# A change to a kernel

A Trainium2 kernel in Tile for eight cores. Each change is traced through the code before it is run; then its result is given, and at the end why.

## The inputs

From the reference program:

~~~python
D_MODEL = 1024
BATCH = 1
SEQ = 2048
DEPTH = 1
N_MIXERS = 4
EXPAND = 2
EXP_WIDTH = EXPAND * D_MODEL
CHUNK = 128
GM_HEADS = 8
GM_HEAD_DIM = EXP_WIDTH // GM_HEADS
CONV_WIDTH = 31
SHORT_CONV_WIDTH = 3
POOL_WINDOWS = (2, 4, 8, 16)
POOL_GROUP = EXP_WIDTH // len(POOL_WINDOWS)
EPS = 1e-6
N_GM = (DEPTH + 3) // N_MIXERS
N_CV = (DEPTH + 2) // N_MIXERS
N_SC = (DEPTH + 1) // N_MIXERS
N_PL = DEPTH // N_MIXERS
kernel_name = "hybrid_interleaved_conv_pool_gmlp_encoder"
_first_inputs = setup_float32
_narrow_inputs = setup_float32
~~~

The reference program's inputs, by name, type and shape, before any split over the cores:

~~~text
x: bfloat16 [1, 2048, 1024]
c: bfloat16 [1, 1024]
norm_g: bfloat16 [1, 1024]
ada_w: bfloat16 [1, 1024, 3072]
ada_b: bfloat16 [1, 3072]
gm_w_in: bfloat16 [1, 1024, 6144]
gm_ln_g: bfloat16 [1, 2048]
gm_ln_b: bfloat16 [1, 2048]
gm_sp_w: bfloat16 [1, 8, 128, 128]
gm_sp_b: bfloat16 [1, 8, 128]
gm_w_out: bfloat16 [1, 2048, 1024]
cv_w_in: bfloat16 [0, 1024, 6144]
cv_dw_w: bfloat16 [0, 31, 2048]
cv_dw_b: bfloat16 [0, 2048]
cv_ln_g: bfloat16 [0, 2048]
cv_ln_b: bfloat16 [0, 2048]
cv_w_out: bfloat16 [0, 2048, 1024]
sc_w_in: bfloat16 [0, 1024, 8192]
sc_conv_w: bfloat16 [0, 3, 2048]
sc_w_out: bfloat16 [0, 2048, 1024]
pl_w_in: bfloat16 [0, 1024, 4096]
pl_w: bfloat16 [0, 4, 512, 512]
pl_b: bfloat16 [0, 4, 512]
pl_scale: bfloat16 [0, 2048]
pl_w_out: bfloat16 [0, 2048, 1024]
final_g: bfloat16 [1024]
~~~

## The kernel

This version passes the check below.

~~~python
import concourse.bass as bass
from concourse import mybir
from concourse.libnrt import PhysicalAddress
from concourse.masks import make_identity
from concourse.replica_groups import get_dma_mask_from_physical, logical_to_physical_core_id
BF = mybir.dt.bfloat16
F32 = mybir.dt.float32
ACT = mybir.ActivationFunctionType
ALU = mybir.AluOpType
ENG = mybir.EngineType
ALL8 = ("core_a", "core_b", "hbm")
EPS = 1e-6
R = 32
G = 128 // R
N = 1024 // G
NP = 256 // R
def input_shard_spec():
    return {"x": (None, ALL8, None)}
def kernel(tc, ins, outs):
    nc = tc.nc
    out = outs[0]
    out2 = out[0] if len(out.shape) == 3 else out
    x = ins["x"][0]
    w_in = ins["gm_w_in"][0]
    w_out = ins["gm_w_out"][0]
    sp_w = ins["gm_sp_w"][0]
    ada_w = ins["ada_w"][0].rearrange("(k p) n -> p k n", p=128)
    ada_b = ins["ada_b"].rearrange("o (k p) -> (o k) p", p=128)
    def rows128(name):
        return ins[name].rearrange("o (k p) -> (o k) p", p=128)
    with (
        tc.sbuf_pool(name="cst", bufs=1) as cst,
        tc.sbuf_pool(name="wts", bufs=1) as wts,
        tc.sbuf_pool(name="act", bufs=1) as act,
        tc.sbuf_pool(name="tmp", bufs=3) as tmp,
        tc.psum_pool(name="ps", bufs=1) as ps,
        tc.manual_schedule(engines={ENG.PE, ENG.DVE, ENG.Activation, ENG.Pool, ENG.SP}),
    ):
        nc.scalar.preload_act_table(ACT.Silu)
        x_sb = [cst.tile([128, 1024], BF, name=f"x{t}", tag=f"x{t}") for t in range(2)]
        nc.sync.dma_start(out=x_sb[0][:], in_=x[0:128, :])
        nc.sync.dma_start(out=x_sb[1][:, 0:768], in_=x[128:256, 0:768])
        crow = cst.tile([8, 128], BF, name="crow")
        nc.sync.dma_start(out=crow[:], in_=rows128("c"))
        vec = cst.tile([32, 128], BF, name="vec")
        vec_ln = cst.tile([32, 128], BF, name="vec_ln")
        nc.gpsimd.dma_start(out=vec[8:32, :], in_=ada_b)
        nc.gpsimd.dma_start(out=vec[0:8, :], in_=rows128("norm_g"))
        nc.gpsimd.dma_start(out=vec_ln[0:16, :], in_=rows128("gm_ln_g"))
        nc.sync.dma_start(out=vec_ln[16:32, :], in_=rows128("gm_ln_b"))
        pid_sp = nc.sync.partition_id()
        pid = nc.scalar.partition_id()
        ada_sb = [cst.tile([128, 6 - 4 * i, 256], BF, name=f"ada{i}") for i in range(2)]
        for i in range(2):
            nc.scalar.dma_start(
                out=ada_sb[i][:], in_=ada_w[:, i * 6:6 + i * 2, bass.ds(pid * 256, 256)]
            )
        nc.scalar.dma_start(out=x_sb[1][:, 768:1024], in_=x[128:256, 768:1024])
        warm = cst.tile([128, 512], BF, name="warm")
        nc.vector.memset(warm[:], 0.0)
        mhalf = cst.tile([128, 2], F32, name="mhalf")
        nc.vector.memset(mhalf[:], -0.5)
        ones = cst.tile([128, 128], BF, name="ones")
        nc.vector.memset(ones[:], 1.0)
        epst = cst.tile([128, 1], F32, name="epst")
        nc.vector.memset(epst[:], EPS)
        ident = cst.tile([128, 128], BF, name="ident")
        make_identity(nc, ident[:])
        pid_dve = nc.vector.partition_id()
        mul = cst.tile([128, 16], F32, name="mul")
        nc.vector.memset(mul[:, 0:8], 1.0)
        flag = cst.tile([128, 8], F32, name="flag")
        nc.vector.memset(flag[:, 0:4], 0.0)
        nc.vector.memset(flag[:, 4:8], 1.0)
        sel = cst.tile([32, 2], BF, name="sel")
        nc.vector.tensor_copy(out=sel[:], in_=ident[0:32, bass.ds(pid_dve * 2 + 8, 2)])
        w4_ks = ((0, 1), (2,), (3,), (4, 5), (6, 7))
        w4 = [wts.tile([128, len(ks), 512], BF, name=f"w4_{i}") for i, ks in enumerate(w4_ks)]
        w4_k = {k: w4[i][:, n, :] for i, ks in enumerate(w4_ks) for n, k in enumerate(ks)}
        w_sb = [
            None if j in (4, 8, 9, 10, 11) else wts.tile([128, 8, 512], BF, name=f"w{j}", tag=f"w{j}")
            for j in range(12)
        ]
        def w_src(j):
            return w_in[:, j * 512:(j + 1) * 512].rearrange("(k p) n -> p k n", p=128)
        spw_sb = cst.tile([128, 4, 256], BF, name="spw_sb", tag="spw")
        for b in range(2):
            nc.sync.dma_start(
                out=spw_sb[b * 64:(b + 1) * 64],
                in_=sp_w[b * 4:(b + 1) * 4].rearrange("h (a two) q -> a h (two q)", two=2),
            )
        def load_w4(i):
            ks = w4_ks[i]
            return nc.sync.dma_start(out=w4[i][:], in_=w_src(4)[:, ks[0]:ks[-1] + 1, :])
        load_w4(0)
        mine = cst.tile([128, 2], F32, name="mine")
        every = cst.tile([128, 8, 2], F32, name="every")
        gmine = cst.tile([128, 1], F32, name="gmine")
        gt = cst.tile([128, 8], BF, name="gt")
        gevery = cst.tile([128, 8, 1], F32, name="gevery")
        rec = [cst.tile([128, 8, N], BF, name=f"rec{q}") for q in range(NP)]
        gv = [act.tile([128, 2048], BF, name=f"gv{t}") for t in range(2)]
        def warmup(n, cols=512):
            for _ in range(n):
                d_ps = ps.tile([128, 512], F32, name="d_ps", tag="mm", bufs=4)
                nc.tensor.matmul(
                    d_ps[:, :cols], lhsT=warm[:, 0:128], rhs=warm[:, :cols], start=True, stop=True
                )
        with tc.collective(
            replica_groups=[list(range(8))], shared_outs=[every[:], gevery[:]], sems=2,
        ) as cc:
            ss = cst.tile([128, 6], F32, name="ss")
            def square_act(t, lo, hi, col):
                nc.scalar.activation(
                    out=gv[0][:, t * 1024 + lo:t * 1024 + hi], in_=x_sb[t][:, lo:hi],
                    func=ACT.Square, scale=1.0 / 32, accum_out=ss[:, col:col + 1],
                )
            def square_dve(t, lo, hi, col):
                nc.vector.scalar_tensor_tensor(
                    gv[1][:, t * 1024 + lo:t * 1024 + hi], x_sb[t][:, lo:hi], 1.0 / 1024,
                    x_sb[t][:, lo:hi], op0=ALU.mult, op1=ALU.mult, accum_out=ss[:, col:col + 1],
                )
            rs = cst.tile([128, 2], F32, name="rs")
            dg = [cst.tile([128, 128], BF, name=f"dg{t}") for t in range(2)]
            square_act(0, 512, 1024, 0)
            square_dve(0, 0, 512, 1)
            square_dve(1, 0, 768, 2)
            nc.vector.scalar_tensor_tensor(
                rs[:, 0:1], ss[:, 0:1], EPS, ss[:, 1:2], op0=ALU.add, op1=ALU.add
            )
            nc.vector.tensor_scalar(ss[:, 4:5], ss[:, 2:3], EPS, None, op0=ALU.add)
            nc.gpsimd.tensor_tensor(rs[:, 0:1], rs[:, 0:1], mhalf[:, 0:1], op=ALU.pow)
            warmup(7)
            ct_ps = ps.tile([128, 8], BF, name="ct_ps", tag="mm", bufs=4)
            nc.tensor.transpose(ct_ps[:], crow[:], ident[0:8, 0:8])
            cact = cst.tile([128, 8], BF, name="cact")
            nc.scalar.activation(out=cact[:], in_=ct_ps[:], func=ACT.Silu)
            vt_ps = ps.tile([128, 32], BF, name="vt_ps", tag="mm", bufs=4)
            nc.tensor.transpose(vt_ps[:], vec[:], ident[0:32, 0:32])
            nc.vector.tensor_copy(out=mul[:, 8:16], in_=vt_ps[:, 0:8])
            cols = cst.tile([128, 32], F32, name="cols")
            nc.vector.tensor_copy(out=cols[:], in_=vt_ps[:])
            mod_ps = ps.tile([128, 2], F32, name="mod_ps", tag="mm", bufs=4)
            nc.tensor.matmul(
                mod_ps[:], lhsT=vec[:], rhs=sel[:], start=True, stop=False, skip_group_check=True
            )
            warmup(2, 384)
            def matvec(half):
                first = None
                for k in range(half * 6, half * 2 + 6):
                    for j in range(2):
                        mm = nc.tensor.matmul(
                            mod_ps[:, j:j + 1],
                            lhsT=ada_sb[k // 6][:, k % 6, j * 128:(j + 1) * 128],
                            rhs=cact[:, k:k + 1], start=False, stop=(k == 7),
                            skip_group_check=True,
                        )
                        first = first or mm
                return first, mm
            nc.vector.tensor_scalar(dg[0][:], ident[:], rs[:, 0:1], None, op0=ALU.mult)
            matvec(0)
            go1, go = matvec(1)
            square_act(1, 768, 1024, 3)
            nc.scalar.preload_act_table(ACT.Gelu_apprx_tanh)
            nc.vector.scalar_tensor_tensor(
                mine[:], mod_ps[:], flag[:, bass.ds(pid_dve, 1)],
                mul[:, bass.ds(pid_dve * 2, 2)], op0=ALU.add, op1=ALU.mult,
            )
            nc.vector.tensor_tensor(rs[:, 1:2], ss[:, 3:4], ss[:, 4:5], op=ALU.add)
            nc.gpsimd.tensor_tensor(rs[:, 1:2], rs[:, 1:2], mhalf[:, 1:2], op=ALU.pow)
            inc = cc.remote_dma_broadcast_einops(
                every[:], mine[:], remote_sem=cc.sems[0], repeat="R p f -> S p R f"
            )
            cc.wait_inc(cc.sems[0], inc, acquire=[every[:]])
            mod = every[:].rearrange("p r f -> p (r f)")
            xt = [
                [ps.tile([128, 4, 128], F32, name="xt", tag=("sp", "acc")[t], bufs=2) for _ in range(2)]
                for t in range(2)
            ]
            def normalise(t):
                for k in (0, 2, 4, 6, 1, 3, 5, 7):
                    nc.tensor.matmul(
                        xt[t][k % 2][:, k // 2, :],
                        lhsT=x_sb[t][:, k * 128:(k + 1) * 128], rhs=dg[t][:], start=True, stop=True,
                    )
            normalise(0)
            spT = cst.tile([128, 8, 128], BF, name="spT")
            st_ps = ps.tile([128, 2, 4, 128], BF, name="st_ps", tag="mm", bufs=4)
            def sp_transpose(ns):
                for n in ns:
                    h, b = n // 2, n % 2
                    nc.tensor.transpose(
                        st_ps[:, b, h, :], spw_sb[:, h, b * 128:(b + 1) * 128], ident[:]
                    )
            lt_ps = ps.tile([128, 32], BF, name="lt_ps", tag="mm", bufs=4)
            nc.tensor.transpose(lt_ps[:], vec_ln[:], ident[0:32, 0:32])
            lcols = cst.tile([128, 32], F32, name="lcols")
            sp_transpose(range(8))
            def gated(inst, after=None):
                tc.add_manual_dep(
                    inst.ins, (after or go).ins.name,
                    mybir.DependencyInfo(mybir.DependencyClass.Sync, mybir.DependencyReason.DATA),
                    reason="short messages go ahead of the bulk loads",
                )
            def load_w(j, half):
                ks = slice(half * 4, half * 4 + 4)
                gated(nc.sync.dma_start(out=w_sb[j][:, ks, :], in_=w_src(j)[:, ks, :]))
            gated(load_w4(1), go1)
            for i in range(2, 5):
                gated(load_w4(i))
            load_w(5, 0)
            load_w(5, 1)
            load_w(6, 0)
            adag = cst.tile([128, 8, 128], BF, name="adag")
            gated(nc.sync.dma_start(out=adag[:], in_=ada_w[:, :, bass.ds(pid_sp * 128 + 2048, 128)]))
            load_w(6, 1)
            load_w(7, 0)
            load_w(7, 1)
            nc.vector.tensor_scalar(dg[1][:], ident[:], rs[:, 1:2], None, op0=ALU.mult)
            scl = mod[:, 8:16]
            hT = [cst.tile([128, 256], BF, name=f"h{k}") for k in range(8)]
            def modulate(t, k):
                dst = hT[k][:, t * 128:(t + 1) * 128]
                src = xt[t][k % 2][:, k // 2, :]
                if k % 2 == 0:
                    nc.vector.tensor_scalar(
                        dst, src, scl[:, k:k + 1], mod[:, k:k + 1], op0=ALU.mult, op1=ALU.add
                    )
                else:
                    nc.scalar.activation(
                        out=dst, in_=src, func=ACT.Identity, scale=scl[:, k:k + 1], bias=mod[:, k:k + 1]
                    )
            normalise(1)
            modulate(0, 0)
            modulate(0, 1)
            v_first = [ps.tile([128, 512], F32, name="v_ps", tag="mm", bufs=4) for t in range(2)]
            def v_mm(v_ps, j, k, t):
                nc.tensor.matmul(
                    v_ps[t][:], lhsT=hT[k][:, t * 128:(t + 1) * 128],
                    rhs=w4_k[k] if j == 0 else w_sb[4 + j][:, k, :],
                    start=(k == 0), stop=(k == 7),
                )
            for k in range(2):
                v_mm(v_first, 0, k, 0)
            for t, k0 in ((1, 0), (0, 2), (1, 2), (0, 4), (1, 4), (0, 6), (1, 6)):
                modulate(t, k0)
                modulate(t, k0 + 1)
            nc.vector.tensor_copy(out=lcols[:], in_=lt_ps[:])
            spT_v = spT[:].rearrange("q (half h) (a two) -> q half h a two", half=2, two=2)
            st_v = st_ps[:].rearrange("q two h (half a) -> q two h half a", half=2)
            for b in range(2):
                for half in range(2):
                    nc.vector.tensor_copy(
                        out=spT_v[:, half, :, :, b], in_=st_v[:, b, :, half, :]
                    )
            A = cst.tile([128, 16, 128], BF, name="A")
            rsum = cst.tile([128, 4, 2], F32, name="rsum")
            rsum_b = cst.tile([128, 4, 2], BF, name="rsum_b")
            rsum_d = tc.dram_tile([128, 8], BF, name="rsum_d")
            spb = cst.tile([128, 1024], BF, name="spb")
            rsb = wts.tile([128, 2, 64, 4, 2], BF, name="rsb", tag="w11")
            def affine(i):
                nc.vector.scalar_tensor_tensor(
                    A[:, i, :].rearrange("p (a two) -> p a two", two=2), rsb[:, i // 8, :, i // 2 % 4, :],
                    lcols[:, 16 + i:17 + i],
                    spb[:, (i // 2) * 128:(i // 2 + 1) * 128].rearrange("p (a two) -> p a two", two=2),
                    op0=ALU.mult, op1=ALU.add,
                )
            gm_done = []
            def gate_products():
                acc = None
                for k in range(8):
                    new = tmp.tile([128, 128], BF if k == 7 else F32, name=f"ga{k}", tag=f"ga{k % 2}", bufs=1)
                    if acc is None:
                        nc.vector.tensor_scalar(
                            new[:], adag[:, k, :], cact[:, k:k + 1], None, op0=ALU.mult)
                    else:
                        nc.vector.scalar_tensor_tensor(
                            new[:], adag[:, k, :], cact[:, k:k + 1], acc[:],
                            op0=ALU.mult, op1=ALU.add)
                    acc = new
                return acc
            def gate_exchange(acc):
                gm_ps = ps.tile([128, 1], F32, name="gm_ps", tag="acc", bufs=2)
                last = nc.tensor.matmul(
                    gm_ps[:], lhsT=acc[:], rhs=ones[:, 0:1], start=True, stop=True)
                gm_done.append(last)
                nc.vector.tensor_tensor(
                    gmine[:], gm_ps[:], cols[:, bass.ds(pid_dve + 24, 1)], op=ALU.add
                )
                inc = cc.remote_dma_broadcast_einops(
                    gevery[:], gmine[:], remote_sem=cc.sems[1], repeat="R p f -> S p R f"
                )
                cc.wait_inc(cc.sems[1], inc, acquire=[gevery[:]])
            pm = cst.tile([128, 128], F32, name="pm")
            pmv = pm[:].rearrange("p (g r) -> p g r", r=R)
            idv = ident[:].rearrange("p (g r) -> p g r", r=R)
            psel = cst.tile([128, R], F32, name="psel")
            nc.gpsimd.tensor_copy(out=psel[:], in_=idv[:, 0, :])
            for g in range(1, G):
                nc.gpsimd.tensor_tensor(psel[:], psel[:], idv[:, g, :], op=ALU.add)
            for g in range(G):
                nc.gpsimd.tensor_copy(out=pmv[:, g, :], in_=psel[:])
            st = [act.tile([128, 4, 6], F32, name=f"st{t}") for t in range(2)]
            vhat = [act.tile([128, 2048], BF, name=f"vh{t}") for t in range(2)]
            rv = act.tile([128, 2], F32, name="rv")
            mv = [act.tile([128, 2], F32, name=f"mv{t}") for t in range(2)]
            for j in range(4):
                if j == 0:
                    v_ps = v_first
                else:
                    v_ps = [ps.tile([128, 512], F32, name="v_ps", tag="mm", bufs=4) for t in range(2)]
                order = [(k, t) for k in range(8) for t in range(2)]
                if j == 0:
                    order[:4] = [(0, 1), (1, 1)]
                for k, t in order:
                    v_mm(v_ps, j, k, t)
                    if j == 2 and (k, t) == (1, 1):
                        nc.sync.dma_start(
                            out=rsum_d[:, :], in_=rsum_b[:].rearrange("a h two -> a (h two)"))
                        for jj in (0, 1):
                            gated(nc.sync.dma_start(out=w_sb[jj][:], in_=w_src(jj)))
                    if j == 3 and (k, t) == (1, 1):
                        gate_exchange(gate_acc)
                        gated(nc.sync.dma_start(
                            out=spb[:],
                            in_=ins["gm_sp_b"].rearrange("o h p -> (o h p)").partition_broadcast(128)))
                        nc.sync.dma_start(
                            out=rsb[:].rearrange("p half a h two -> p (half a h two)"),
                            in_=rsum_d[:, :].rearrange("a x -> (a x)").partition_broadcast(128))
                        for jj in (2, 3):
                            gated(nc.sync.dma_start(out=w_sb[jj][:], in_=w_src(jj)), gm_done[0])
                for t in range(2):
                    sl = slice(j * 512, (j + 1) * 512)
                    nc.scalar.activation(out=gv[t][:, sl], in_=v_ps[t][:], func=ACT.Gelu_apprx_tanh)
                    nc.vector.bn_stats(out=st[t][:, j, :], in_=gv[t][:, sl])
                if j == 1:
                    gate_acc = gate_products()
                if j == 0:
                    nc.vector.tensor_reduce(
                        rsum[:], spw_sb[:].rearrange("a h (two q) -> a h two q", two=2),
                        axis=mybir.AxisListType.X, op=ALU.add,
                    )
                    nc.gpsimd.tensor_copy(out=rsum_b[:], in_=rsum[:])
            for t in range(2):
                nc.vector.bn_aggr(out=mv[t][:], in_=st[t][:].rearrange("p a b -> p (a b)"))
                nc.vector.tensor_scalar(rv[:, t:t + 1], mv[t][:, 1:2], EPS, None, op0=ALU.add)
            nc.gpsimd.tensor_tensor(rv[:], rv[:], mhalf[:], op=ALU.pow)
            nc.gpsimd.tensor_copy(out=gt[:], in_=gevery[:].rearrange("p r o -> p (r o)"))
            for t in range(2):
                nc.vector.tensor_scalar(
                    vhat[t][:], gv[t][:], mv[t][:, 0:1], rv[:, t:t + 1],
                    op0=ALU.subtract, op1=ALU.mult,
                )
        gate_d = tc.dram_tile([8, 128], BF, name="gate_d")
        gate = cst.tile([128, 1024], BF, name="gate")
        def late_loads():
            for jj in range(8, 12):
                w_sb[jj] = wts.tile([128, 8, 512], BF, name=f"w{jj}", tag=f"w{jj}")
                gated(nc.sync.dma_start(out=w_sb[jj][:], in_=w_src(jj)), gm_done[0])
                if jj == 8:
                    nc.sync.dma_start(out=gate_d[:, :].rearrange("r p -> p r"), in_=gt[:])
                if jj == 9:
                    nc.sync.dma_start(
                        out=gate[:],
                        in_=gate_d[:, :].rearrange("r p -> (r p)").partition_broadcast(128))
        wo_sb = []
        fgq = cst.tile([128, N], BF, name="fgq")
        xqh = [
            cst.tile([128, NP // 2, N], BF, name="xq0", tag="x0"),
            cst.tile([128, NP // 2 - 1, N], BF, name="xq1"),
        ]
        def tail_loads():
            for j in range(4):
                w = wts.tile([128, 4, 1024], BF, name=f"wo{j}", tag=f"w{4 + j}")
                src = w_out[j * 512:(j + 1) * 512, :].rearrange("(k p) n -> p k n", p=128)
                for b in range(2):
                    ks = slice(b * 2, b * 2 + 2)
                    gated(nc.sync.dma_start(out=w[:, ks, :], in_=src[:, ks, :]))
                wo_sb.append(w)
            for t in range(2):
                xr = x[t * 128:(t + 1) * 128, :].rearrange("(q r) (g n) -> g r q n", r=R, g=G)
                for g in range(G):
                    pr = slice(g * R, (g + 1) * R)
                    if t == 0:
                        gated(nc.sync.dma_start(
                            out=fgq[pr, :],
                            in_=ins["final_g"][g * N:(g + 1) * N].partition_broadcast(R)))
                    gated(nc.sync.dma_start(
                        out=xqh[t][pr, :, :], in_=xr[g][:, 0:xqh[t].shape[1], :]))
        with tc.collective(
            replica_groups=[list(range(8))],
            shared_outs=[t[:] for t in rec], sems=NP,
        ) as cc:
            uT, uv = {}, {}
            def spatial(i):
                s_ps = ps.tile([128, 2, 128], F32, name="s_ps", tag="sp", bufs=2)
                for n in range(2):
                    nc.tensor.matmul(
                        s_ps[:, n, :], lhsT=vhat[n][:, i * 128:(i + 1) * 128],
                        rhs=spT[:, i // 2, :], start=True, stop=True,
                    )
                vs = tmp.tile([128, 2, 128], BF, name="vs")
                nc.vector.scalar_tensor_tensor(
                    vs[:], s_ps[:], lcols[:, i:i + 1],
                    A[:, i:i + 1, :].to_broadcast([128, 2, 128]), op0=ALU.mult, op1=ALU.add,
                )
                p = act.tile([128, 256], BF, name=f"uv{i}")
                nc.vector.tensor_tensor(
                    p[:], uT.pop(i)[:], vs[:].rearrange("p a b -> p (a b)"), op=ALU.mult
                )
                uv[i] = p
            def proj(i, w, func, dst):
                u_ps = ps.tile([128, 256], F32, name="u_ps", tag="mm", bufs=4)
                c0 = (i % 4) * 128
                for k in range(8):
                    nc.tensor.matmul(
                        u_ps[:], lhsT=w[:, k, c0:c0 + 128], rhs=hT[k][:],
                        start=(k == 0), stop=(k == 7),
                    )
                nc.scalar.activation(out=dst[:], in_=u_ps[:], func=func)
            LAG = 5
            for i in range(16):
                uT[i] = tmp.tile([128, 256], BF, name="uT", bufs=LAG + 2)
                proj(i, w_sb[i // 4], ACT.Gelu_apprx_tanh, uT[i])
                if i == 3:
                    late_loads()
                    tail_loads()
                if i == LAG - 1:
                    affine(0)
                    affine(1)
                if i >= LAG:
                    spatial(i - LAG)
                    for c in (2 * (i - LAG) + 2, 2 * (i - LAG) + 3):
                        if c < 16:
                            affine(c)
            gT = []
            for i in range(16):
                sz = tmp.tile([128, 256], BF, name="sz")
                proj(i, w_sb[8 + i // 4], ACT.Silu, sz)
                if i < LAG:
                    spatial(16 - LAG + i)
                g = uv[i]
                nc.vector.tensor_tensor(g[:], uv[i][:], sz[:], op=ALU.mult)
                gT.append(g)
                for c in {6: (0, 1), 7: (2, 3), 9: (4, 5), 11: (6, 7), 12: (8,), 13: (9, 10),
                          14: (11,), 15: (12, 13, 14, 15)}.get(i, ()):
                    w = wo_sb[c // 4][:, c % 4, :]
                    eng = nc.gpsimd if c in (1, 3, 5, 7, 10, 13) else nc.vector
                    eng.tensor_tensor(w, w, gate[:], op=ALU.mult)
            outv = out2.rearrange("(s q r) (g n) -> q g r s n", s=8, q=NP, g=G)
            nc.scalar.preload_act_table(ACT.Abs_reciprocal_sqrt)
            state = {}
            LAST = NP - 1
            def total_of(q):
                sq = state[q][1]
                tot = ps.tile([128, 1], F32, name="tot", tag="sp", bufs=2)
                for g in range(G):
                    cs = slice(g * R, (g + 1) * R)
                    nc.tensor.matmul(
                        tot[cs, :], lhsT=pm[:, cs], rhs=sq[:], start=True, stop=True,
                        tile_position=(0, g * R),
                    )
                rms = tmp.tile([128, 1], F32, name="rms")
                nc.scalar.activation(
                    out=rms[:], in_=tot[:], func=ACT.Abs_reciprocal_sqrt, scale=1.0 / 1024, bias=epst[:]
                )
                state[q] = (state[q][0], rms)
            def scale_out(q):
                r, rms = state[q]
                rp = tmp.tile([128, 1], F32, name="rp")
                rp = rms
                nc.vector.tensor_scalar(rec[q][:, 0, :], r[:], rp[:], None, op0=ALU.mult)
            o_ps = {}
            def project(q, i):
                if q not in o_ps:
                    tag, bufs = (("acc", 2), ("acc", 2), ("mm", 4))[q % 3]
                    o_ps[q] = ps.tile([128, N], F32, name="o_ps", tag=tag, bufs=bufs)
                    if q == LAST:
                        rows = slice(q * R % 128, q * R % 128 + R)
                        for g in range(G):
                            nc.tensor.matmul(
                                o_ps[q][g * R:(g + 1) * R, :], lhsT=ident[:, rows],
                                rhs=x_sb[1][:, g * N:(g + 1) * N],
                                start=True, stop=False, tile_position=(0, g * R),
                            )
                for g in range(G):
                    nc.tensor.matmul(
                        o_ps[q][g * R:(g + 1) * R, :],
                        lhsT=gT[i][:, q * R:(q + 1) * R],
                        rhs=wo_sb[i // 4][:, i % 4, g * N:(g + 1) * N],
                        start=(i == 0 and q < LAST), stop=(i == 15), tile_position=(0, g * R),
                    )
            for q in range(2):
                for i in range(12):
                    project(q, i)
            done_at = {(2, 7): 0, (2, 13): 1, (LAST, 7): LAST - 1}
            done_at.update({(q, 9): q - 1 for q in range(3, LAST)})
            for q in range(NP):
                for i in range(12 if q < 2 else 0, 16):
                    project(q, i)
                    if (q, i) in done_at:
                        total_of(done_at[q, i])
                        if done_at[q, i] != 1:
                            scale_out(done_at[q, i])
                if q < LAST:
                    r = tmp.tile([128, N], F32, name="r", bufs=2)
                    nc.vector.tensor_tensor(
                        r[:], o_ps[q][:], xqh[q * 2 // NP][:, q % (NP // 2), :], op=ALU.add
                    )
                else:
                    r = o_ps[q]
                if q == 2:
                    scale_out(1)
                sq = tmp.tile([128, 1], F32, name="sq")
                junk2 = tmp.tile([128, N], BF, name="junk2", bufs=1)
                nc.scalar.activation(out=junk2[:], in_=r[:], func=ACT.Square, accum_out=sq[:])
                rf = tmp.tile([128, N], F32, name="rf", bufs=2)
                nc.vector.tensor_tensor(rf[:], r[:], fgq[:], op=ALU.mult)
                state[q] = (rf, sq)
            total_of(NP - 1)
            scale_out(NP - 1)
            for arm in tc.SwitchCoreId([ENG.Pool, ENG.SP], n=256):
                rank = arm.logical % 8
                if rank == 0:
                    cc.wait_entry_barrier(synchronizes=[rec[0][:]])
                    total = sum(
                        get_dma_mask_from_physical(
                            logical_to_physical_core_id(arm.logical + s, arm.node_id_4),
                            arm.pa.phys,
                        ).bit_count()
                        for s in range(1, 8)
                    )
                    for q in range(NP):
                        cc.wait_inc(cc.sems[q], total, acquire=[rec[q][:]])
                        for g in range(G):
                            nc.sync.dma_start(out=outv[q, g], in_=rec[q][g * R:(g + 1) * R, :, :])
                else:
                    tgt = logical_to_physical_core_id(arm.logical - rank, arm.node_id_4)
                    pa = PhysicalAddress.from_phys(tgt)
                    for q in range(NP):
                        cc.remote_dma(
                            rec[q][:, rank, :], rec[q][:, 0, :], remote_sem=cc.sems[q],
                            pid=pa.pnc, routing_id=pa.rid,
                            dma_engine_mask=get_dma_mask_from_physical(arm.pa.phys, tgt),
                        )
~~~

## The check

Each version is built for the chip and then run in the instruction-level simulator with its race detector on. The run must end, and the outputs must be finite and agree with the reference within bounds. A version can fail by a data race, a semaphore race, a deadlock, NaN or inf, wrong values, a read of memory that it has not written, or a refusal by the build. The simulator fills memory that was never written with NaN and refuses most reads of bytes that still belong to an earlier tile. Tile gives a tile its slot at its first write; tiles of one tag take their slots in the order in which the code first writes them, while other ready work may be reordered; a deadlock over slots is found when the kernel is built.

## Change 1, to the kernel above

~~~diff
--- before.py
+++ after.py
@@ -39,7 +39,7 @@
         nc.scalar.preload_act_table(ACT.Silu)
         x_sb = [cst.tile([128, 1024], BF, name=f"x{t}", tag=f"x{t}") for t in range(2)]
         nc.sync.dma_start(out=x_sb[0][:], in_=x[0:128, :])
-        nc.sync.dma_start(out=x_sb[1][:, 0:768], in_=x[128:256, 0:768])
+        nc.sync.dma_start(out=x_sb[1][:, 0:896], in_=x[128:256, 0:896])
         crow = cst.tile([8, 128], BF, name="crow")
         nc.sync.dma_start(out=crow[:], in_=rows128("c"))
         vec = cst.tile([32, 128], BF, name="vec")
@@ -55,7 +55,7 @@
             nc.scalar.dma_start(
                 out=ada_sb[i][:], in_=ada_w[:, i * 6:6 + i * 2, bass.ds(pid * 256, 256)]
             )
-        nc.scalar.dma_start(out=x_sb[1][:, 768:1024], in_=x[128:256, 768:1024])
+        nc.scalar.dma_start(out=x_sb[1][:, 896:1024], in_=x[128:256, 896:1024])
         warm = cst.tile([128, 512], BF, name="warm")
         nc.vector.memset(warm[:], 0.0)
         mhalf = cst.tile([128, 2], F32, name="mhalf")
@@ -124,7 +124,7 @@
             dg = [cst.tile([128, 128], BF, name=f"dg{t}") for t in range(2)]
             square_act(0, 512, 1024, 0)
             square_dve(0, 0, 512, 1)
-            square_dve(1, 0, 768, 2)
+            square_dve(1, 0, 896, 2)
             nc.vector.scalar_tensor_tensor(
                 rs[:, 0:1], ss[:, 0:1], EPS, ss[:, 1:2], op0=ALU.add, op1=ALU.add
             )
@@ -160,16 +160,17 @@
             nc.vector.tensor_scalar(dg[0][:], ident[:], rs[:, 0:1], None, op0=ALU.mult)
             matvec(0)
             go1, go = matvec(1)
-            square_act(1, 768, 1024, 3)
+            square_act(1, 896, 1024, 3)
             nc.scalar.preload_act_table(ACT.Gelu_apprx_tanh)
             nc.vector.scalar_tensor_tensor(
                 mine[:], mod_ps[:], flag[:, bass.ds(pid_dve, 1)],
                 mul[:, bass.ds(pid_dve * 2, 2)], op0=ALU.add, op1=ALU.mult,
             )
-            nc.vector.tensor_tensor(rs[:, 1:2], ss[:, 3:4], ss[:, 4:5], op=ALU.add)
-            nc.gpsimd.tensor_tensor(rs[:, 1:2], rs[:, 1:2], mhalf[:, 1:2], op=ALU.pow)
             inc = cc.remote_dma_broadcast_einops(
                 every[:], mine[:], remote_sem=cc.sems[0], repeat="R p f -> S p R f"
+            )
+            nc.gpsimd.scalar_tensor_tensor(
+                rs[:, 1:2], ss[:, 3:4], ss[:, 4:5], mhalf[:, 1:2], op0=ALU.add, op1=ALU.pow
             )
             cc.wait_inc(cc.sems[0], inc, acquire=[every[:]])
             mod = every[:].rearrange("p r f -> p (r f)")
~~~

### Trace

1. The diff, hunk by hunk.
- Hunk 1: the SP load of `x_sb[1]` widens from columns 0:768 to 0:896. Buffer `x_sb[1]`, tag `x1`.
- Hunk 2: the Activation-queue load of the rest shrinks from 768:1024 to 896:1024.
- Hunk 3: `square_dve(1, 0, 768, 2)` becomes `square_dve(1, 0, 896, 2)`. It reads `x_sb[1]`, writes junk into `gv[1]` and the sum into `ss[:, 2:3]`.
- Hunk 4a: `square_act(1, 768, 1024, 3)` becomes `square_act(1, 896, 1024, 3)`. It writes junk into `gv[0]` and the sum into `ss[:, 3:4]`.
- Hunk 4b: the DVE add into `rs[:, 1:2]` and the Pool pow on it are removed. After the broadcast is issued, one `nc.gpsimd.scalar_tensor_tensor` takes `ss[:, 3:4]`, scalar `ss[:, 4:5]` and `mhalf[:, 1:2]`, with ops add and pow, into `rs[:, 1:2]`.
No PSUM bank, pool tag, tile shape or semaphore count changes.

2. Hunks 1 and 2: do the two loads still cover `x_sb[1]` once? 0:896 is 896 columns and 896:1024 is 128; the sum is 1024 with no overlap. Source slices match destination slices in both. Bytes per partition are 1792 and 256, starting at offsets 0 and 1792, aligned for bf16. The tile is `[128, 1024]` as before. Both DMAs keep 128 partitions outermost, so the shape rules on engine count are unaffected. Covered.

3. Hunk 3 reads. `square_dve(1, 0, 896, 2)` reads `x_sb[1][:, 0:896]`, exactly the bytes of the SP load. It depends on one DMA, as before. Output goes to `gv[1][:, 1024:1920]`; `gv[1]` is `[128, 2048]`, so the end 1920 is in bounds. Is the junk range shared with another writer? `square_dve(0, 0, 512, 1)` writes `gv[1][:, 0:512]` on the same engine; disjoint. Later the Gelu of j=2 writes `gv[1][:, 1024:1536]` and that of j=3 writes 1536:2048. These are cross-engine write-after-write pairs with the DVE junk. Junk 0:768 formerly ended at 1792, so it overlapped the j=3 slice (1536:1792) already; the overlap now reaches 1920, in the same slice. Tile tracks the access history per tile and orders the ACT write after the DVE write. Closed.

4. Hunk 4a. `square_act(1, 896, 1024, 3)` reads `x_sb[1][:, 896:1024]`, the bytes of the Activation-queue load. It writes `gv[0][:, 1920:2048]`, in bounds; the earlier ACT junk is 512:1024 in `gv[0]`. `scale=1.0/32` squared is 1/1024, matching the DVE factor 1/1024. So `ss[:,2]` + `ss[:,3]` is the mean square over 896 + 128 = 1024 columns. The arithmetic holds.

5. Hunk 4b, arithmetic. Before: `ss[:, 4:5]` = `ss[:, 2:3]` + EPS by the DVE `tensor_scalar`; `rs1` = `ss3` + `ss4`; then `rs1 ** mhalf`, with mhalf = -0.5. What does the new form compute? In this kernel `scalar_tensor_tensor(out, in0, scalar, in1, op0, op1)` is used as (in0 op0 scalar) op1 in1: `rs[:, 0:1]` takes `ss[:, 0:1]`, EPS, `ss[:, 1:2]` with add, add; `affine` takes rsb, lcols, spb with mult, add. So the new result is (ss3 + ss4) ** mhalf[:, 1:2] = (mean + EPS) ** -0.5. Operand order for pow is base first, as in the removed `tensor_tensor(rs, rs, mhalf, op=ALU.pow)`. The value is the same, and the base is positive, so no NaN comes from the pow.

6. Legality on Pool. Are the operands in a memory GpSimd may touch? `ss`, `mhalf` and `rs` are all `cst` SBUF tiles, F32. The Trainium skill's GPSIMD page bars only PSUM among memories, and there is no PSUM operand here. Shapes: `rs[:, 1:2]`, `ss[:, 3:4]` and `mhalf[:, 1:2]` are all [128, 1]; the scalar `ss[:, 4:5]` is [128, 1] F32, the pointer-scalar form. All start at partition 0. Is `scalar_tensor_tensor` an instruction that Pool accepts? Every other use in the printed kernel is on `nc.vector`. Pool is shown running `tensor_tensor` with pow, add and mult, and `tensor_copy`. The Trainium skill does not say whether this opcode is available on Pool, nor whether pow is accepted as op1 there. That remains an open risk of a build refusal, resting on no printed line.

7. Who writes each operand before the read? `mhalf` has its memset of the whole `[128, 2]` on DVE early. `ss[:, 4:5]` is written by the DVE `tensor_scalar` in the third group, still present. `ss[:, 3:4]` is written by `square_act(1, 896, 1024, 3)` through `accum_out`, traced earlier than the new instruction. All three writers precede it in trace order, so dependencies are recorded and cross-engine semaphores generated. `rs` column 1 formerly had a DVE writer and then a Pool in-place pass; now one Pool writer.

8. The reader of `rs[:, 1:2]`: `nc.vector.tensor_scalar(dg[1][:], ident[:], rs[:, 1:2], ...)`, traced well after the new instruction. Pool to DVE, a recorded read-after-write. Column 0 has its own reader for `dg[0]`, traced before. The new Pool write touches column 1 only. Nothing reads column 1 between the old place and the new place: `remote_dma_broadcast_einops` takes `every` and `mine`. Closed by the line for `dg[1]`.

9. Order on Pool, since the engine list of `tc.manual_schedule` includes `ENG.Pool`, so program order on that queue matters. The new instruction now stands after the broadcast and before `cc.wait_inc(cc.sems[0], inc, acquire=[every[:]])`. Could it split a pair that must be adjacent? `inc` is returned by the broadcast and used by the wait; the statement between reassigns neither `inc` nor `cc`. The printed lines do not show which engine issues the broadcast or the wait.

10. Deadlock: can the Pool instruction block something it depends on? If the broadcast is issued on Pool, it waits for `mine`, a DVE product of `mod_ps`. The new instruction waits for `ss3` (ACT) and `ss4` (DVE). ACT's `square_act(1, ...)` waits on its queue's DMA of `x_sb[1]` and follows Silu and the earlier square; none of these waits on Pool's new instruction. In the other direction, the broadcast before the change stood behind the pow, waiting for ACT and DVE; now the broadcast goes first. DVE's `mine` no longer has the `rs` add behind it; the next DVE item in code order is the `dg[1]` product, which waits for Pool. Pool waits for DVE only on `ss[:, 4:5]`, issued much earlier. If the wait sits on Pool, the new instruction precedes it and is not held by it. No cycle.

11. Pool neighbours. The preceding compute on Pool is `rs[:, 0:1]` pow, which writes column 0; the new one neither reads nor writes it. The following is `tensor_copy(out=psel[:], in_=idv[:, 0, :])`, unrelated. The skill's warning that consecutive Pool instructions are not a barrier between Q7 cores concerns partitions written by another core; each core here works on its own 16 partitions and reads nothing the previous Pool instruction wrote. The removed in-place chain takes only its DVE-to-Pool wait with it. On DVE the skill warns that a same-engine read-after-write needs a semaphore, and the removed add was the only DVE reader of `ss[:, 4:5]`; the read is now cross-engine.

12. Bytes in flight for later users. `x_sb[0]` gives its slot to `xq0`, tag `x0`; that tag is untouched. `x_sb[1]` stays live through the `q == LAST` matmuls, and its split is only by columns. `normalise(1)` reads `x_sb[1]` in 128-column blocks; k=6 covers 768:896, now from the SP DMA, and k=7 covers 896:1024 from the Activation DMA. Each block depends on its recorded writer. No space grows.

13. Weighing. Sums, coverage, ordering and the two-op arithmetic all close. The riskiest new access is the Pool read of `ss[:, 3:4]` and `ss[:, 4:5]`, closed by `accum_out=ss[:, col:col + 1]` and by the `tensor_scalar` into `ss[:, 4:5]`, both traced before it. The one remaining doubt is whether the build accepts `scalar_tensor_tensor` with add and pow on Pool; no printed line refuses it, and pow and a two-input op are already accepted on that engine. The forecast is a pass, with a build refusal as the main alternative.

Verdict before the run: it passes the check (chance of passing: 71 in 100).

### Result

The version was refused by the build.

~~~text
ValueError: I-249: Engine Pool is invalid for TensorScalarPtr instruction. Must be DVE. A scalar_tensor_tensor runs only on the Vector engine (DVE), and the compiler refuses the program. Use nc.vector.scalar_tensor_tensor
~~~

## Trying a fix

Step 6 named this risk. I-249 refuses the change's `nc.gpsimd.scalar_tensor_tensor`, a TensorScalarPtr instruction that must be DVE. Two `nc.gpsimd.tensor_tensor` calls, add then pow, supply the same value after the broadcast and keep the work on Pool, off `nc.vector`.

~~~diff
--- before.py
+++ after.py
@@ -170,7 +170,6 @@
                 every[:], mine[:], remote_sem=cc.sems[0], repeat="R p f -> S p R f"
             )
-            nc.gpsimd.scalar_tensor_tensor(
-                rs[:, 1:2], ss[:, 3:4], ss[:, 4:5], mhalf[:, 1:2], op0=ALU.add, op1=ALU.pow
-            )
+            nc.gpsimd.tensor_tensor(rs[:, 1:2], ss[:, 3:4], ss[:, 4:5], op=ALU.add)
+            nc.gpsimd.tensor_tensor(rs[:, 1:2], rs[:, 1:2], mhalf[:, 1:2], op=ALU.pow)
             cc.wait_inc(cc.sems[0], inc, acquire=[every[:]])
             mod = every[:].rearrange("p r f -> p (r f)")
~~~

Pool already runs `tensor_tensor` with add on F32 in the `psel` loop and with pow on `rs[:, 0:1]`, so the build should accept both. The new risk is the read after write of `rs[:, 1:2]` inside Pool; Tile records it, and both instructions start at partition 0, so each core reads its own partitions. No tile or semaphore count is added. A second fault hidden by the refusal, from the 896 split or the later place, looks unlikely. Chance of passing: 93 in 100.

The patched version passed the check.

The run confirms that the build takes both `tensor_tensor` calls on Pool and that the check then passes; the patched version was not run on a chip, and no run tested the 896-column split alone. The patch cures the fault and gives up only the fused form. The forecast's "add on F32 in the `psel` loop" is half right: `psel` is F32, but `idv` views `ident`, which is BF. The printed code shows no other place to mend.

## Why change 1 failed

The rule that decides the case comes from the build's message: a `scalar_tensor_tensor` runs only on the Vector engine, whatever its operations. No skill page is needed for it. Before the change the lines were protected because the add and the pow were two separate `tensor_tensor` calls, the add on `nc.vector` and the pow on `nc.gpsimd`, so Pool was never given the refused instruction.

On a chip. The build refuses this version, so no program exists and nothing reaches a chip.

The trace in hindsight. Step 6 reached the exact place and asked "Is `scalar_tensor_tensor` an instruction that Pool accepts?", but left it as an open risk. Step 13 then leaned on "pow and a two-input op are already accepted on that engine". Those are uses of `tensor_tensor`, a different instruction; acceptance of one does not carry over to a form that also takes a pointer scalar and a second operation. The printed code shows every other `scalar_tensor_tensor` on `nc.vector`. That pattern is a warning, not a proof, yet it called for more weight on a refusal.

Step 11 has a slip in "takes only its DVE-to-Pool wait with it": the removed add also read `ss[:, 3:4]`, which ACT writes, so an ACT-to-DVE dependency goes too. Step 10 treated `cc.wait_inc` as possibly sitting on Pool; by default it executes nothing and holds no engine. Step 10's "Pool waits for DVE only on `ss[:, 4:5]`" leaves out `mhalf`, which a DVE memset writes early, as step 7 notes. None of this has a part in the refusal.

To carry over. When a change moves or fuses work onto Pool, check the instruction itself for that engine: `scalar_tensor_tensor` is accepted only on the Vector engine, even where Pool runs `tensor_tensor` with the same operations.
